# A change to a kernel

A Trainium2 kernel in raw Bass. Each change is traced through the code before it is run; then its result is given, and at the end why.

## The inputs

From the reference program:

~~~python
D_MODEL = 1024
BATCH = 1
SEQ = 512
DEPTH = 2
MLA_HEADS = 8
MLA_NOPE_DIM = 128
MLA_ROPE_DIM = 64
MLA_V_DIM = 128
MLA_Q_RANK = 384
MLA_KV_RANK = 256
ROPE_THETA = 10000.0
SWA_Q_HEADS = 16
SWA_KV_HEADS = 4
SWA_HEAD_DIM = 64
WINDOW = 128
REL_BUCKETS = 32
REL_MAX_DIST = 128
D_FF = 4 * D_MODEL
BLOCK = 128
LN_EPS = 1e-5
RMS_EPS = 1e-6
DEPTH_2 = 1
CONV_W = D_MODEL // 2
N_HEADS = 8
HEAD_DIM = (D_MODEL - CONV_W) // N_HEADS
ATTN_W = N_HEADS * HEAD_DIM
IN_COLS = 3 * CONV_W + 3 * ATTN_W
CONV_K = 3
D_FF_2 = 2816
PLE_DIM = 256
DILATED_PAIRS = ((128, 1), (512, 4), (2048, 16))
EPS = 1e-6
_drawn_inputs = setup_inputs
def setup_inputs(seed=0):
    out = dict(first_inputs(seed))
    for name, value in second_inputs(seed + 1).items():
        if name != "x":
            out[name + "_2"] = value
    return out
def setup_inputs(seed=0):
    import zlib
    import numpy as np
    out = dict(_drawn_inputs(seed))
    spreads = {}
    factors = {'mla_g_q': 8.0,
     'mla_g_kv': 8.0,
     'swa_sinks': 8.0,
     'rel_bias': 3.158,
     'conv_b_2': 8.0,
     'q_norm_g_2': 4.221,
     'k_norm_g_2': 4.064,
     'ffn_conv_b_2': 8.0,
     'g_ple_2': 21.594}
    for name, (base, spread) in spreads.items():
        noise = np.random.default_rng([zlib.crc32(name.encode()), seed]).standard_normal(out[name].shape)
        drawn = base * np.exp(spread * noise) if base else spread * noise
        out[name] = __import__('jax').numpy.asarray(drawn.astype(out[name].dtype))
    for name, factor in factors.items():
        out[name] = (out[name] * factor).astype(out[name].dtype)
    return out
~~~

## The kernel

This version passes the check below. Parts that the changes do not touch are left out, as marked.

~~~python
from contextlib import ExitStack
import numpy as np
import concourse.bass as bass
from concourse import mybir
ALU = mybir.AluOpType
ACT = mybir.ActivationFunctionType
F32 = mybir.dt.float32
F32R = mybir.dt.float32r
P = 128
T = 512
D = 1024
KT = D // P
BANK = 512
SLAB = 2048
ALPHA = float((2 * 2) ** 0.25)
LN_EPS, RMS_EPS = 1e-5, 1e-6
Q_RANK, KV_RANK = 384, 256
MLA_SCALE = float((128 + 64) ** -0.5)
HEAD_SCALE = 64.0 ** -0.5
# ... lines 20 to 24 left out
MLP0 = 15
SWA_KV = 47
SWA_Q = 49
SWA_OUT = 53
MLP1 = 57
CONV = 89
# ... lines 31 to 41 left out
SUM_READY = {"mla_q": 1, "mla_kv": 2, "ln": 2, "conv": 19, "ffn": 20, "ple": 21}
SQUARED = {"mix": 28, "conv": 32, "dil": 34, "ffn": 42, "ple": 46}
RSTD = {"mix": 1, "attn": 2, "ffn": 3, "ple": 4}
# ... lines 45 to 57 stand in the diff
    return slice(HALF * h, HALF * (h + 1))
def slab_width(g):
    if MLA_HALF <= g < MLA_OUT:
# ... lines 61 to 66 left out
VEC = {}
# ... lines 68 to 75 left out
LINE = 384
class Heads:
    def __init__(self, band):
        first = [max(0, i - 1) if band else 0 for i in range(4)]
        self.key0 = [f * P for f in first]
        self.tiles = [list(range(first[i], i + 1)) for i in range(4)]
        self.width = [len(t) * P for t in self.tiles]
        self.off = [sum(self.width[:i]) for i in range(4)]
# ... lines 84 to 94 left out
        self.groups = [[0, 1], [2, 3]] if band else [[0, 2], [1], [3]]
        self.order = [i for group in self.groups for i in group]
# ... lines 97 to 99 left out
CAUSAL, BAND = Heads(False), Heads(True)
def program(nc, slabs, x_t, ple_t, vecs, rel_bias, onehot, line_mask, rope, mats, causal, dilated, out):
    ctx = ExitStack()
    with ctx:
        def sem(name):
            return ctx.enter_context(nc.semaphore(name))
# ... lines 106 to 108 left out
        w_hi = [keep(f"w_hi{s}", [P, SLAB], F32R) for s in range(2)]
        w_lo = [keep(f"w_lo{s}", [P, SLAB], F32R) for s in range(2)]
        act_hi = keep("act_hi", [P, KT, T], F32R)
        act_lo = keep("act_lo", [P, KT, T], F32R)
        y = keep("y", [P, KT, T])
        with ExitStack() as shared:
            s_pt2_hi = shared.enter_context(nc.sbuf_tensor("s_pt2_hi", [P, BAND.total], F32R))
            s_pt2_lo = shared.enter_context(nc.sbuf_tensor("s_pt2_lo", [P, BAND.total], F32R))
# ... lines 117 to 119 left out
        ident, ones, ones64, swap = (mat[:, i, :] for i in range(4))
        eps = keep("eps", [P, 2])
        sum1 = keep("sum1", [P, T])
        sum2 = keep("sum2", [P, T])
        rstd = keep("rstd", [P, T])
        stat = keep("stat", [P, T])
# ... lines 126 to 132 left out
        rden = keep("rden", [P, 4 * 16])
        negsink = keep("negsink", [P, 16])
        ps = ctx.enter_context(nc.psum_tensor("ps", [P, 8, BANK], F32))
        floors = [0]
        def part(floor, *specs):
            made = []
            with ExitStack() as shared:
                if floor:
                    floors[0] += 1
                    shared.enter_context(nc.sbuf_tensor(f"floor{floors[0]}", [P, floor], F32))
# ... lines 143 to 159 left out
        strips, top_strips = part(top, ("strips", [P, SLAB], F32))
# ... lines 161 to 163 left out
        o_hi, o_lo, gap = part(0, ("o_hi", [P, KT, T], F32R), ("o_lo", [P, KT, T], F32R))
# ... lines 165 to 167 left out
        (sq_hi, sq_lo, sv_hi, sv_lo, s_prob, s_pt_hi, s_pt_lo, _) = part(
            top_strips, ("sq_hi", [P, 4, T], F32R), ("sq_lo", [P, 4, T], F32R), ("sv_hi", [P, 8, 3 * 64], F32R),
            ("sv_lo", [P, 8, 3 * 64], F32R), ("s_prob", [P, 2, BAND.total], F32), ("s_pt_hi", [P, BAND.total], F32R),
            ("s_pt_lo", [P, BAND.total], F32R))
# ... lines 172 to 188 left out
        s_pt_hi, s_pt_lo = (s_pt_hi, s_pt2_hi), (s_pt_lo, s_pt2_lo)
        bias_line = nc.dram_tensor("bias_line", (16, LINE), F32, kind="Internal").ap()
        bias_rows = nc.dram_tensor("bias_rows", (16, P, LINE), F32, kind="Internal").ap()
# ... lines 192 to 194 left out
        cast_hi, cast_lo = sem("cast_hi"), sem("cast_lo")
        slab_done = sem("slab_done")
        slab_read = sem("slab_read")
        act_ready = sem("act_ready")
# ... lines 199 to 205 left out
        half_done, half_read = sem("half_done"), sem("half_read")
# ... lines 207 to 211 left out
            sem("rope_in"), sem("rope_swapped"), sem("rope_out"), sem("rope_hi"), sem("rope_lo"))
        proj_hi = sem("proj_hi")
        relu_done, sqr_done, hid_split = sem("relu_done"), sem("sqr_done"), sem("hid_split")
        line_done, line_ready, line_stored, rows_stored = (sem("line_done"), sem("line_ready"),
                                                           sem("line_stored"), sem("rows_stored"))
        strips_landed = sem("strips_landed")
        v_zeroed, u_zeroed = sem("v_zeroed"), sem("u_zeroed")
        qk_sq, qk_full = sem("qk_sq"), sem("qk_full")
        dil_ready = sem("dil_ready")
        mix_sq, mix_hi = sem("mix_sq"), sem("mix_hi")
        conv_done, silu_done, ffh_done, ffh_hi = sem("conv_done"), sem("silu_done"), sem("ffh_done"), sem("ffh_hi")
# ... lines 223 to 226 left out
        class Attention:
            def __init__(self, name, heads, score_banks, trans_bank, ahead):
                self.h, self.score_banks, self.trans_bank, self.ahead = heads, score_banks, trans_bank, ahead
                self.scored = sem(name + "_scored")
                self.biased = sem(name + "_biased")
                self.exped = sem(name + "_exped")
                self.summed = sem(name + "_summed")
                self.normed = sem(name + "_normed")
                self.turned = sem(name + "_turned")
                self.turn_hi = sem(name + "_turn_hi")
                self.turn_lo = sem(name + "_turn_lo")
                self.mixed = sem(name + "_mixed")
# ... lines 239 to 247 stand in the diff
            return vec[:, at:at + 1]
        def f32(ap):
# ... lines 250 to 256 left out
        def banks(g):
            flip = MLA_OUT <= g < MLP0 or g >= MIX_OUT
            return 2 * ((g + flip) % 2)
        def by_halves(b):
# ... lines 261 to 266 stand in the diff
            return 4 if g - 2 in AFTER_NORM else banks(g)
        block = ctx.enter_context(nc.Block())
        @block.sync
        def _(sp):
# ... lines 271 to 278 left out
            with sp.Fori(1, SLABS // 2) as n:
                for s in range(2):
                    sp.wait_ge(cast_lo, n * 2 + (s - 1))
                    sp.dma_start(stage[s][:, :], slabs[bass.ds(n * 2 + s, 1)].rearrange("a p w -> p (a w)"))\
                      .then_inc(landed[s], 16)
        @block.gpsimd
# ... lines 285 to 302 stand in the diff
            nc.gpsimd.memset(gate[:, :, 0:2], 0.0).then_inc(u_zeroed, 1)
        @block.scalar
        def _(act):
# ... lines 306 to 310 left out
            def cast(g, more=0, width=None):
                if g >= SLABS:
                    return
                s, p, w = g % 2, place(g), width or slab_width(g)
                act.wait_ge(landed[s], 16 * (g // 2 + s) + more * 8)
                if g >= 2:
                    act.wait_ge(slab_done, place_free(g) + more)
                nc.scalar.activation(w_hi[p][:, 0:w], stage[s][:, 0:w], ACT.Copy).then_inc(cast_hi, 1)
# ... lines 319 to 325 left out
            def load_table(func):
                link(nc.scalar.activation(table_mark[:, :], eps[:, 0:1], func))
            def exps(a, prob, u, sink=None):
                h = a.h
                for k, i in enumerate(h.order):
                    n = 4 * (u % 16) + i
                    act.wait_ge(a.biased, 4 * u + k + 1)
                    part = prob[:, u % 2, h.off[i]:h.off[i] + h.width[i]]
                    nc.scalar.activation(part, part, ACT.Exp, scale=-1.0, bias=negmax[:, n:n + 1],
                                         accum_out=rowsum[:, n:n + 1]).then_inc(a.exped, 1)
                if sink is not None:
                    n = 4 * (u % 16)
                    nc.scalar.activation(sinkexp[:, n:n + 4], negmax[:, n:n + 4], ACT.Exp, bias=sink)\
                        .then_inc(a.exped, 1)
            def turn_hi(a, pt_hi, u):
                for n, w in enumerate(a.h.segments):
                    act.wait_ge(a.turned, a.nseg * u + n + 1)
                    if n == 0 and a is not swa and u:
                        act.wait_ge(a.mixed, u)
                    nc.scalar.activation(pt_hi[:, BANK * n:BANK * n + w], ps[:, a.trans_bank + n, 0:w],
                                         ACT.Copy).then_inc(a.turn_hi, 1)
# ... lines 347 to 384 left out
            for half in range(2):
# ... lines 386 to 412 left out
                for u in range(u0, u0 + 4):
                    if u < u0 + 3:
                        exps(mla, m_prob, u + 1)
                    turn_hi(mla, m_pt_hi, u)
                    if u > u0:
# ... lines 418 to 433 stand in the diff
                        act.wait_ge(half_read, 3 * n + j)
                    else:
# ... lines 436 to 438 left out
                def apply(h, pairs):
                    c = half_cols(h)
                    for p in pairs:
                        act.wait_ge(norm_z, 8 * n + 4 * h + p + 1)
                        for t in (2 * p, 2 * p + 1):
                            ins = nc.scalar.activation(y[:, t, c], y[:, t, c], ACT.Identity, bias=col(beta, t),
                                                       scale=col(gain, t))
# ... lines 446 to 467 left out
            def mlp(first, layer):
# ... lines 469 to 493 left out
                        cast(first + 8 + j + 2, r * 8)
                for j in range(4):
# ... lines 496 to 502 stand in the diff
            act.wait_ge(slab_done, g + 1)
            nc.scalar.activation(halves(swa_k_hi[:, :, :]), by_halves(banks(g)), ACT.Copy).then_inc(proj_hi, 1)
            cast(g + 3)
            act.wait_ge(slab_done, g + 2)
            for e in range(2):
# ... lines 508 to 546 stand in the diff
            layer_norm(MLP1 + 28, 3, "mlp_g1", "mlp_b1", True)
            for p in range(4):
                act.wait_ge(act_ready, LN_3 + 8 + 2 * p + 2)
# ... lines 550 to 662 left out
        def _(dve):
# ... lines 664 to 668 left out
            def split(dst, src, hi):
                return nc.vector.tensor_tensor(dst, src, f32(hi), ALU.subtract)
            def split_scaled(dst, src, scale, hi, op=ALU.mult):
                return nc.vector.scalar_tensor_tensor(dst, src, scale, f32(hi), op, ALU.subtract)
            def cast(g, more=0, width=None):
                if g >= SLABS:
                    return
                s, p, w = g % 2, place(g), width or slab_width(g)
                dve.wait_ge(cast_hi, g + 1 + more)
                split(w_lo[p][:, 0:w], stage[s][:, 0:w], w_hi[p][:, 0:w]).then_inc(cast_lo, 1)
# ... lines 679 to 682 left out
            def invert_root(name, width=4, at=0):
                v, s, r, q = (x[:, at:at + width] for x in (tok_v, tok_s, tok_r, tok_q))
                dve.wait_ge(std_ready, NORM[name])
                if name in ("mix", "attn", "ffn", "ple"):
                    dve.wait_ge(spread_done, NORM[name] - 1)
                link(nc.vector.reciprocal(r, s))
# ... lines 689 to 701 stand in the diff
                        nc.vector.tensor_tensor_reduce(
                            prob[:, u % 2, h.off[i]:h.off[i] + w], ps[:, at + bank, c:c + w], table(w),
# ... lines 704 to 711 stand in the diff
                                                 ALU.add))
# ... lines 713 to 720 stand in the diff
            def turn_lo(a, pt_hi, pt_lo, u):
                for n, w in enumerate(a.h.segments):
                    dve.wait_ge(a.turn_hi, a.nseg * u + n + 1)
                    split(pt_lo[:, BANK * n:BANK * n + w], ps[:, a.trans_bank + n, 0:w],
                          pt_hi[:, BANK * n:BANK * n + w]).then_inc(a.turn_lo, 1)
            def sums(tiles, squares, squared, first, last, with_mean):
                for dst, parts, wait in ((sum1, [y[:, t, :] for t in tiles], False), (sum2, squares, True)):
# ... lines 728 to 731 left out
                    if first and len(parts) == 2:
                        ins = nc.vector.tensor_tensor(dst[:, :], parts[0], parts[1], ALU.add)
                        parts = []
                    elif first:
                        ins = nc.vector.tensor_copy(dst[:, :], parts[0])
                        parts = []
                    for k, part in enumerate(parts):
                        ins = nc.vector.tensor_tensor(dst[:, :], dst[:, :], part, ALU.add)
# ... lines 740 to 745 left out
            def add(t, c, source, scaled):
                part = y[:, t:t + 2, c]
                if scaled:
                    return nc.vector.scalar_tensor_tensor(part, part, ALPHA, source, ALU.mult, ALU.add)
                return nc.vector.tensor_tensor(part, part, source, ALU.add)
# ... lines 751 to 763 stand in the diff
                        dve.wait_ge(half_done, 3 * n + j)
                    else:
                        dve.wait_ge(slab_done, g + 1)
                    add(2 * j, c, half_banks(banks(g), h), scaled).then_inc(slab_read if h else half_read, 1)
                def half_sums(h, j):
# ... lines 769 to 774 left out
                    ins = nc.vector.tensor_tensor(sum1[:, c], sum1[:, c], y[:, t + 1, c], ALU.add)
# ... lines 776 to 888 left out
            nc.vector.tensor_scalar(negsink[:, :], vec[:, VEC["sink"]:VEC["sink"] + 16], -1.0, None, ALU.mult)
# ... lines 890 to 974 left out
            dve.wait_ge(proj_hi, 12 + 1)
            split(halves(swa_k_lo[:, :, :]), by_halves(banks(g)), halves(swa_k_hi[:, :, :])).then_inc(slab_read, 1)
            cast(g + 3)
            dve.wait_ge(proj_hi, 12 + 2)
            for e in range(2):
                c = slice(128 * e, 128 * e + 64)
# ... lines 981 to 1023 stand in the diff
            for p in range(4):
                dve.wait_ge(sq_done, SQUARED["mix"] + p + 1)
                if p == 0:
                    ins = nc.vector.tensor_tensor(sum2[:, :], tmp[:, 0, 0, :], tmp[:, 0, 1, :], ALU.add)
                else:
                    link(nc.vector.tensor_tensor(sum2[:, :], sum2[:, :], tmp[:, p % 2, 0, :], ALU.add))
                    ins = nc.vector.tensor_tensor(sum2[:, :], sum2[:, :], tmp[:, p % 2, 1, :], ALU.add)
# ... lines 1031 to 1039 left out
            for i in range(2):
# ... lines 1041 to 1066 left out
                if i:
                    link(nc.vector.tensor_tensor(sum1[:, :], sum1[:, :], tmp[:, 1, 0, :], ALU.add))
                    nc.vector.tensor_tensor(sum1[:, :], sum1[:, :], tmp[:, 1, 1, :], ALU.add).then_inc(sum_ready, 1)
                else:
                    link(nc.vector.tensor_tensor(sum1[:, :], tmp[:, 1, 0, :], tmp[:, 1, 1, :], ALU.add))
            mean_squares("conv", 7, 2.0)
# ... lines 1073 to 1079 stand in the diff
                    nc.vector.scalar_tensor_tensor(yc[:, t, :], yc[:, t, :], col("g_oc", t), ps[:, 7, :],
                                                   ALU.mult, ALU.mult).then_inc(conv_done, 1)
                    dve.wait_ge(mix_hi, t + 1)
                    split(o_lo[:, t, :], yc[:, t, :], o_hi[:, t, :]).then_inc(act_ready, 1)
# ... lines 1084 to 1130 left out
                qk_full_out(1)
                qk_lo(1)
# ... lines 1133 to 1139 stand in the diff
                    bias(dil, d_prob, u, lambda w: strips[:, c + T - w:c + T])
                    divide(dil, d_prob, u)
                def dil_out(u):
                    r, t = 64 * (u % 2), u // 2
                    dve.wait_ge(sq_done, SQUARED["dil"] + u + 1)
                    ins = split_scaled(o_lo[r:r + 64, 4 + t, :], ps[r:r + 64, 6 + u % 2, :],
                                       vec[r:r + 64, VEC["g_oa"] + t:VEC["g_oa"] + t + 1],
                                       o_hi[r:r + 64, 4 + t, :]).then_inc(dil.out_read, 1)
                    if u % 2:
                        if t:
                            ins = nc.vector.tensor_tensor(sum2[:, :], sum2[:, :], stat[:, :], ALU.add)
                        else:
                            dve.wait_ge(tok_ready, NORM["mix"])
                            ins = nc.vector.tensor_copy(sum2[:, :], stat[:, :])
# ... lines 1154 to 1256 left out
        def _(pe):
            def product(out, l_hi, l_lo, r_hi, r_lo, start, stop, shared=False):
                mm = nc.tensor.matmul
                mm(out, l_lo, r_hi, start=start, stop=False, skip_group_check=shared)
                mm(out, l_hi, r_hi, start=False, stop=False, skip_group_check=shared)
                return mm(out, l_hi, r_lo, start=False, stop=stop, skip_group_check=shared)
# ... lines 1263 to 1278 left out
            def plain(g, kt=KT, hi=act_hi, lo=act_lo, ready=None, more=0, n=2, free=None):
                b = out_banks(g)
                gemm(g, [ps[:, b + m, :] for m in range(n)], kt, hi, lo, ready, more, free)
            def act_tiles(gen):
                return lambda k: pe.wait_ge(act_ready, gen + k + 1)
            def half_gemm(g, h, hi, lo, ready=None):
                s, bank, c = place(g), out_banks(g) + h, half_cols(h)
                pe.wait_ge(cast_lo, g + 1)
                for k in range(KT):
                    if ready:
                        ready(k)
                    for m in range(2):
                        w = (k * 2 + m) * P
                        last = product(ps[:, bank, HALF * m:HALF * (m + 1)], w_hi[s][:, w:w + P],
                                       w_lo[s][:, w:w + P], hi[:, k, c], lo[:, k, c], k == 0 and m == 0,
                                       k == KT - 1, True)
                return last
# ... lines 1296 to 1321 left out
            def between(steps, then=None):
                def ready(k):
                    if k in steps:
                        steps[k]()
                    if then:
                        then(k)
                return ready
            def score(a, u, operands, first):
                h, at = a.h, a.score_banks[u % 2]
                for m, group in enumerate(h.groups):
                    v = u - a.ahead
                    if v >= first:
                        read = 4 * v + sum(len(x) for x in h.groups[:m + 1])
                        pe.wait_ge(a.biased, read)
                    for i in group:
                        bank, c = h.place[i]
                        dst = ps[:, at + bank, c:c + h.width[i]]
                        parts = operands(u, i, slice(h.key0[i], h.key0[i] + h.width[i]))
# ... lines 1340 to 1345 stand in the diff
                for n in range(a.nseg):
                    if u:
                        pe.wait_ge(a.turn_lo, a.nseg * (u - 1) + n + 1)
                    for i, j, c in h.blocks(n):
                        need = h.order.index(i) + 1
# ... lines 1351 to 1360 stand in the diff
                    last.then_inc(a.turned, 1)
            def mix(a, u, bank, pt_hi, pt_lo, v_of, start=True, stop=True):
                for j, (reach, seg, c) in enumerate(a.h.keys):
                    pe.wait_ge(a.turn_lo, a.nseg * u + seg + 1)
                    c += BANK * seg
                    w = reach * P
                    last = product(ps[:, bank, j * P:j * P + w], *v_of(u, j), pt_hi[:, c:c + w], pt_lo[:, c:c + w],
                                   start and j == 0, stop and j == 3, True)
                if stop:
                    last.then_inc(a.mixed, 1)
# ... lines 1371 to 1461 left out
            def half_spread(n, h):
                pe.wait_ge(tok_ready, NORM[f"ln{n}{'ab'[h]}"])
                for i in range(2):
                    last = nc.tensor.matmul(ps[:, 5 + 2 * h, i * P:(i + 1) * P],
# ... lines 1466 to 1474 stand in the diff
                half_gemm(g + 2, 0, hi, lo).then_inc(half_done, 1)
                half_gemm(g, 1, hi, lo, between({5: lambda: half_stats(n, 0)})).then_inc(slab_done, 1)
                half_gemm(g + 1, 1, hi, lo, between({2: lambda: half_spread(n, 0)})).then_inc(slab_done, 1)
                pe.wait_ge(slab_read, g + 1)
                half_gemm(g + 2, 1, hi, lo).then_inc(slab_done, 1)
            def norm_tiles(gen, h):
                def ready(k):
                    if k % 2 == 0:
                        pe.wait_ge(act_ready, gen + 8 * h + k + 2)
# ... lines 1484 to 1515 left out
            def swa_operands(u, i, keys):
                t, q, r = (u // 2) % 4, slice(i * P, (i + 1) * P), 64 * (u % 2)
                return [(sq_hi[r:r + 64, t, q], sq_lo[r:r + 64, t, q], swa_k_hi[r:r + 64, u // 8, keys],
                         swa_k_lo[r:r + 64, u // 8, keys])]
            def swa_values(u, j):
# ... lines 1521 to 1534 stand in the diff
            values(g + 1, between({1: lambda: half_stats(1, 1)}), (0, 1))
            half_gemm(g + 2, 0, act_hi, act_lo, between({2: lambda: half_spread(1, 1)}))
            half_gemm(g, 1, act_hi, act_lo, norm_tiles(LN_1, 1)).then_inc(slab_done, 1)
# ... lines 1538 to 1564 stand in the diff
                token_sums(sum2, 6).then_inc(tok_sums, 1)
            after_norm(CONV, 3, LN_3, between({1: mix_sums, 5: lambda: spread("mix", 6).then_inc(spread_done, 1)}))
# ... lines 1567 to 1698 left out
    half = 32
# ... lines 1700 to 1706 left out
    heads = np.kron(np.eye(2), np.full((64, 64), 1.0 / 64))
# ... lines 1708 to 1741 left out
    for half in range(2):
# ... lines 1743 to 1755 left out
    order = head_order()
# ... lines 1757 to 1764 left out
    for half in range(2):
# ... lines 1766 to 1769 left out
    for before, count in ((0, FF_A), (FF_A, FF_B)):
# ... lines 1771 to 1786 left out
    parts = {"g_q": tiles(a["mla_g_q"][0]), "g_kv": tiles(a["mla_g_kv"][0]), "g_mix": tiles(a["g_mix_2"][0]),
             "conv_w": tiles(a["conv_w_2"][0]), "conv_b": tiles(a["conv_b_2"][0]),
             "qn_g": tiles(np.tile(a["q_norm_g_2"][0], 2)), "kn_g": tiles(np.tile(a["k_norm_g_2"][0], 2)),
             "g_oc": tiles(a["g_out_conv_2"][0]), "g_oa": tiles(a["g_out_attn_2"][0]),
             "g_ffn": tiles(a["g_ffn_2"][0]), "fconv_w": tiles(a["ffn_conv_w_2"][0]),
             "fconv_b": tiles(a["ffn_conv_b_2"][0]), "g_ple": tiles(a["g_ple_2"][0]),
# ... lines 1793 to 1798 left out
    for name, part in parts.items():
# ... lines 1800 to 1827 left out
~~~

## The check

Each version is built for the chip and then run in the instruction-level simulator with its race detector on. The run must end, and the outputs must be finite and agree with the reference within bounds. A version can fail by a data race, a semaphore race, a deadlock, NaN or inf, wrong values, a read of memory that it has not written, or a refusal by the build. The simulator fills memory that was never written with NaN and refuses most reads of bytes that still belong to an earlier tile. The race detector takes semaphore waits and drains, with what follows from them, as order. Queue order serves between TensorE's matmuls and transposes, except in the row-tile case below; on another engine it does not order a compute instruction's write after an earlier compute instruction's read, whatever the distance. It also counts as data races, when nothing orders them, two engines on one PSUM bank and 32-partition quadrant, reads included; two matmuls from different row tiles of one tiling mode into one bank and quadrant; and two Pool instructions in which different Q7 cores both read or both write the same 16 partitions, the cores being counted from each operand's start partition. A wait on an engine's compute instruction covers its earlier compute instructions. Most reads of SBUF or PSUM bytes last written under another tensor's name are refused, padding included.

## Change 1, to the kernel above

~~~diff
--- before.py
+++ after.py
@@ -45,13 +45,13 @@
 X_IN, MLA_O, LN_0, LN_1, SWA_O, LN_2, LN_3, MIX_Y, FFN_X, PLE_X = 0, 8, 16, 32, 48, 56, 72, 88, 96, 104
 HALF = T // 2
 AFTER_NORM = (MLP0, SWA_KV, MLP1, CONV)
-THIRDS = tuple(g + x for g in AFTER_NORM for x in (-1, 2))
+THIRDS = (MLP0 - 1, MLP0 + 2, SWA_KV - 1, SWA_KV + 2, MLP1 - 2, MLP1 + 1, CONV - 1, CONV + 2)
 def place(g):
     if g in THIRDS:
         return 2
     return (g + sum(g > n for n in THIRDS)) % 2
 def place_free(g):
-    if g + 1 in AFTER_NORM:
+    if g in THIRDS and g + 1 in AFTER_NORM:
         return g - 2
     return 1 + max(n for n in range(g) if place(n) == place(g))
 def half_cols(h):
@@ -239,9 +239,10 @@
                 self.out_hi = sem(name + "_out_hi")
                 self.out_read = sem(name + "_out_read")
                 self.nseg = len(heads.segments)
-        pool_normed = sem("pool_normed")
+        tile_done, tile_hi, tile_read = sem("tile_done"), sem("tile_hi"), sem("tile_read")
+        den_spread, den_copied = sem("den_spread"), sem("den_copied")
         mla = Attention("mla", CAUSAL, [0, 0], 3, 1)
-        swa = Attention("swa", BAND, [2, 0], 4, 2)
+        swa = Attention("swa", BAND, [0, 2], 4, 2)
         dil = Attention("dil", CAUSAL, [0, 0], 3, 1)
         def col(name, i=0):
             at = VEC[name] + i
@@ -261,6 +262,8 @@
             return ps[:, b:b + 2, :].rearrange("p h (m c) -> p m h c", m=2)
         def halves(ap3d):
             return ap3d.rearrange("p m (h c) -> p m h c", h=2)
+        def q_bank(j):
+            return 7 if j else 6
         def half_banks(b, h):
             return ps[:, b + h, :].rearrange("p (m c) -> p m c", m=2)
         def out_banks(g):
@@ -285,18 +288,9 @@
         def _(pool):
             nc.gpsimd.memset(eps[:, 0:1], LN_EPS).then_inc(eps_set, 1)
             nc.gpsimd.memset(eps[:, 1:2], RMS_EPS).then_inc(eps_set, 1)
-            def divide(u):
-                h = swa.h
-                for i in (2, 3):
-                    pool.wait_ge(swa.summed, u + 1)
-                    n = 4 * u + i
-                    part = s_prob[:, u % 2, h.off[i]:h.off[i] + h.width[i]]
-                    nc.gpsimd.tensor_scalar(part, part, rden[:, n:n + 1], None, ALU.mult).then_inc(pool_normed, 1)
             pool.wait_ge(slab_done, SWA_KV + 1)
             for v in (sv_hi, sv_lo):
                 nc.gpsimd.memset(v[:, :, 64:128].bitcast(F32), 0.0).then_inc(v_zeroed, 1)
-            for u in range(16):
-                divide(u)
             pool.wait_ge(act_ready, LN_3 + 1)
             nc.gpsimd.memset(u_pad[:, :, 0:2], 0.0).then_inc(u_zeroed, 1)
             pool.wait_ge(act_ready, FFN_X + 1)
@@ -418,16 +412,21 @@
                         mla_out(u - 1)
                 cast(g + 5)
                 mla_out(u0 + 3)
-            def load_bias(half):
-                act.dma_start(strips[:, :].rearrange("p (h j) -> p h j", h=8),
-                              bass.AP(bias_rows.tensor, 8 * half * P * LINE + P - 1,
-                                      [[LINE - 1, P], [P * LINE, 8], [1, 2 * P]])).then_inc(strips_landed, 16)
+            def load_bias(u, heads):
+                at = 2 * P * (u % 8)
+                act.dma_start(strips[:, at:at + 2 * P * heads].rearrange("p (h j) -> p h j", h=heads),
+                              bass.AP(bias_rows.tensor, u * P * LINE + P - 1,
+                                      [[LINE - 1, P], [P * LINE, heads], [1, 2 * P]])).then_inc(strips_landed, 16)
             def layer_norm(first, n, gain, beta, last=False):
+                if first == SWA_OUT:
+                    cast(first + 3)
                 act.wait_ge(slab_read, first + 1)
                 nc.scalar.activation(tmp[:, 0, :, :], y[:, 0:2, :], ACT.Square).then_inc(sq_done, 1)
-                cast(first + 2)
+                if first != SWA_OUT:
+                    cast(first + 2)
                 load_table(ACT.Sqrt)
-                cast(first + 3)
+                if first != SWA_OUT:
+                    cast(first + 3)
                 def squares(h, j):
                     c = half_cols(h)
                     if h == 0:
@@ -496,7 +495,7 @@
                     up(first + 24 + j, j, 0, 16 * layer + 12)
             layer_norm(MLA_OUT, 0, "mix_g0", "mix_b0")
             act.wait_ge(rows_stored, 16)
-            load_bias(0)
+            load_bias(0, 8)
             mlp(MLP0, 0)
             layer_norm(MLP0 + 28, 1, "mlp_g0", "mlp_b0")
             g = SWA_KV
@@ -508,39 +507,49 @@
                 ins = nc.scalar.activation(sv_hi[:, :, 128 * e:128 * e + 64], head_values(g + 1, e), ACT.Copy)
             ins.then_inc(proj_hi, 1)
             cast(g + 4)
-            for half in range(2):
-                g = SWA_Q + 2 * half
-                if half:
-                    act.wait_ge(swa.biased, 32)
-                    load_bias(1)
-                for p in range(2):
-                    b = out_banks(g + p)
-                    act.wait_ge(slab_done, g + p + 1)
-                    if half == 0 and p == 0:
-                        nc.scalar.activation(halves(sq_hi[:, 0:2, :]), by_halves(b), ACT.Copy, scale=HEAD_SCALE)\
-                            .then_inc(proj_hi, 1)
-                    else:
-                        nc.scalar.activation(sq_hi[:, 2 * p:2 * p + 2, :], ps[:, b:b + 2, :], ACT.Copy,
-                                             scale=HEAD_SCALE).then_inc(proj_hi, 1)
-                    if p == 0:
-                        if half:
-                            cast(g + 2)
-                        load_table(ACT.Exp)
-                u0 = 8 * half
-                for u in (u0, u0 + 1):
-                    exps(swa, s_prob, u, col("sink", u))
-                def swa_out(t):
-                    act.wait_ge(swa.mixed, t + 1)
-                    nc.scalar.activation(o_hi[:, t, :], ps[:, 6 + t % 2, :], ACT.Copy).then_inc(swa.out_hi, 1)
-                for u in range(u0, u0 + 8):
-                    turn_hi(swa, s_pt_hi[u % 2], u)
-                    if u + 2 < u0 + 8:
-                        exps(swa, s_prob, u + 2, col("sink", u + 2))
-                    if u % 2 == 0 and u > u0:
-                        swa_out(u // 2 - 1)
-                cast(g + 3)
-                swa_out(u0 // 2 + 3)
-            act.wait_ge(swa.biased, 64)
+            act.wait_ge(slab_done, SWA_Q + 1)
+            nc.scalar.activation(halves(sq_hi[:, 0:2, :]), by_halves(out_banks(SWA_Q)), ACT.Copy, scale=HEAD_SCALE)\
+                .then_inc(proj_hi, 1)
+            load_table(ACT.Exp)
+            def q_hi(j):
+                if j % 2 == 0:
+                    act.wait_ge(tile_done, j // 2 + 1)
+                else:
+                    act.wait_ge(slab_done, SWA_Q + 1 + j // 2 + 1)
+                nc.scalar.activation(sq_hi[:, (j + 2) % 4, :], ps[:, q_bank(j), :], ACT.Copy, scale=HEAD_SCALE)\
+                    .then_inc(tile_hi, 1)
+            def swa_out(t):
+                act.wait_ge(swa.out_read, t + 1)
+                nc.scalar.activation(o_hi[:, t, :], (stat, rstd)[t % 2][:, :], ACT.Copy).then_inc(swa.out_hi, 1)
+            exps(swa, s_prob, 0, col("sink", 0))
+            q_hi(0)
+            exps(swa, s_prob, 1, col("sink", 1))
+            for p in range(8):
+                if p in (1, 3):
+                    act.wait_ge(swa.biased, 16 if p == 1 else 32)
+                    load_bias(8 if p == 1 else 12, 4)
+                turn_hi(swa, s_pt_hi[0], 2 * p)
+                if p != 1 and p <= 5:
+                    q_hi(p or 1)
+                if p:
+                    swa_out(p - 1)
+                turn_hi(swa, s_pt_hi[1], 2 * p + 1)
+                if p < 7:
+                    exps(swa, s_prob, 2 * p + 2, col("sink", 2 * p + 2))
+                act.wait_ge(den_spread, p + 1)
+                nc.scalar.activation((sum1, sum2)[p % 2][:, :], ps[:, 4, :], ACT.Copy).then_inc(den_copied, 1)
+                if p < 7:
+                    exps(swa, s_prob, 2 * p + 3, col("sink", 2 * p + 3))
+                if p == 1:
+                    cast(SWA_Q + 3)
+                elif p == 3:
+                    cast(SWA_OUT)
+                elif p == 5:
+                    cast(SWA_OUT + 1)
+                elif p == 6:
+                    act.wait_ge(swa.biased, 64)
+                    cast(SWA_OUT + 2)
+            swa_out(7)
             act.dma_start(strips[:, :], dilated[0]).then_inc(strips_landed, 16)
             layer_norm(SWA_OUT, 2, "mix_g1", "mix_b1")
             mlp(MLP1, 1)
@@ -689,13 +698,16 @@
                 link(nc.vector.scalar_tensor_tensor(q, r, -0.5, r, ALU.mult, ALU.mult))
                 link(nc.vector.tensor_tensor(q, q, v, ALU.mult))
                 nc.vector.scalar_tensor_tensor(r, q, 1.5, r, ALU.add, ALU.mult).then_inc(tok_ready, 1)
+            def scored_before(a, u, m):
+                n = len(a.h.groups)
+                return n * (u - u % 2) + 2 * m + u % 2 if a is swa else n * u + m
             def bias(a, prob, u, table, floor=None):
                 h, at = a.h, a.score_banks[u % 2]
                 if u >= 2:
                     dve.wait_ge(a.turned, a.nseg * (u - 1))
                 k = 0
                 for m, group in enumerate(h.groups):
-                    dve.wait_ge(a.scored, len(h.groups) * u + m + 1)
+                    dve.wait_ge(a.scored, scored_before(a, u, m) + 1)
                     for i in group:
                         bank, c = h.place[i]
                         w, n = h.width[i], 4 * (u % 16) + i
@@ -704,8 +716,8 @@
                             -1.0, HUGE if floor is None else floor, ALU.add, ALU.min,
                             negmax[:, n:n + 1]).then_inc(a.biased, 1)
                         k += 1
-            def divide(a, prob, u, sink=False):
-                h, n = a.h, 4 * (u % 16)
+            def invert_sum(a, u, sink=False):
+                n = 4 * (u % 16)
                 if sink:
                     dve.wait_ge(a.exped, 5 * u + 5)
                     link(nc.vector.tensor_tensor(rowsum[:, n:n + 4], rowsum[:, n:n + 4], sinkexp[:, n:n + 4],
@@ -713,8 +725,11 @@
                 else:
                     dve.wait_ge(a.exped, 4 * u + 4)
                 nc.vector.reciprocal(rden[:, n:n + 4], rowsum[:, n:n + 4]).then_inc(a.summed, 1)
+            def divide(a, prob, u):
+                h, n = a.h, 4 * (u % 16)
+                invert_sum(a, u)
                 dve.wait_ge(a.summed, u + 1)
-                for i in h.order[:2 if sink else 4]:
+                for i in h.order:
                     part = prob[:, u % 2, h.off[i]:h.off[i] + h.width[i]]
                     nc.vector.tensor_scalar(part, part, rden[:, n + i:n + i + 1], None, ALU.mult)\
                         .then_inc(a.normed, 1)
@@ -751,13 +766,17 @@
             def add_out(g, t, more=0, scaled=False):
                 b = banks(g)
                 dve.wait_ge(slab_done, g + 1 + more)
-                add(t, slice(0, T), ps[:, b:b + 2, :], scaled).then_inc(slab_read, 1)
+                source = ps[:, 2:8:5, :] if g == SWA_OUT else ps[:, b:b + 2, :]
+                add(t, slice(0, T), source, scaled).then_inc(slab_read, 1)
             def layer_norm(first, n, scaled=False, last=False):
                 add_out(first, 0, scaled=scaled)
+                if first == SWA_OUT:
+                    cast(first + 3)
                 dve.wait_ge(slab_read, first + 1)
                 sums([0, 1], [tmp[:, 0, k, :] for k in range(2)], 7 * n + 1, True, False, True)
-                cast(first + 2)
-                cast(first + 3)
+                if first != SWA_OUT:
+                    cast(first + 2)
+                    cast(first + 3)
                 def add_half(h, j):
                     g, c = first + j, half_cols(h)
                     if h == 0:
@@ -981,43 +1000,56 @@
                 ins = split(sv_lo[:, :, c], head_values(g + 1, e), sv_hi[:, :, c])
             ins.then_inc(slab_read, 1)
             cast(g + 4)
-            for half in range(2):
-                g = SWA_Q + 2 * half
-                for p in range(2):
-                    b = out_banks(g + p)
-                    dve.wait_ge(proj_hi, 14 + 2 * half + p + 1)
-                    if half == 0 and p == 0:
-                        for m in range(2):
-                            ins = split_scaled(sq_lo[:, m, :].rearrange("p (h c) -> p h c", h=2),
-                                               by_halves(b)[:, m, :, :], HEAD_SCALE,
-                                               sq_hi[:, m, :].rearrange("p (h c) -> p h c", h=2))
-                        ins.then_inc(slab_read, 1)
-                    else:
-                        split_scaled(sq_lo[:, 2 * p:2 * p + 2, :], ps[:, b:b + 2, :], HEAD_SCALE,
-                                     sq_hi[:, 2 * p:2 * p + 2, :]).then_inc(slab_read, 1)
-                    if half and p == 0:
-                        cast(g + 2)
-                dve.wait_ge(strips_landed, 16 * (half + 1))
-                u0 = 8 * half
-                def swa_bias(u):
-                    c = 2 * P * (u % 8)
-                    bias(swa, s_prob, u, lambda w: strips[:, c + 2 * P - w:c + 2 * P], negsink[:, u:u + 1])
-                swa_bias(u0)
-                swa_bias(u0 + 1)
-                divide(swa, s_prob, u0, True)
-                def swa_out(t):
-                    dve.wait_ge(swa.out_hi, t + 1)
-                    split(o_lo[:, t, :], ps[:, 6 + t % 2, :], o_hi[:, t, :]).then_inc(act_ready, 1)
-                for u in range(u0, u0 + 8):
-                    if u + 1 < u0 + 8:
-                        divide(swa, s_prob, u + 1, True)
-                    turn_lo(swa, s_pt_hi[u % 2], s_pt_lo[u % 2], u)
-                    if u + 2 < u0 + 8:
-                        swa_bias(u + 2)
-                    if u % 2 == 0 and u > u0:
-                        swa_out(u // 2 - 1)
-                cast(g + 3)
-                swa_out(u0 // 2 + 3)
+            dve.wait_ge(proj_hi, 12 + 3)
+            for m in range(2):
+                ins = split_scaled(sq_lo[:, m, :].rearrange("p (h c) -> p h c", h=2),
+                                   by_halves(out_banks(SWA_Q))[:, m, :, :], HEAD_SCALE,
+                                   sq_hi[:, m, :].rearrange("p (h c) -> p h c", h=2))
+            ins.then_inc(slab_read, 1)
+            def q_lo(j):
+                t = (j + 2) % 4
+                dve.wait_ge(tile_hi, j + 1)
+                split_scaled(sq_lo[:, t, :], ps[:, q_bank(j), :], HEAD_SCALE, sq_hi[:, t, :])\
+                    .then_inc(slab_read if j % 2 else tile_read, 1)
+            def swa_bias(u):
+                c = 2 * P * (u % 8)
+                bias(swa, s_prob, u, lambda w: strips[:, c + 2 * P - w:c + 2 * P], negsink[:, u:u + 1])
+            def swa_divide(p):
+                dve.wait_ge(den_copied, p + 1)
+                nc.vector.tensor_tensor((stat, rstd)[p % 2][:, :], ps[:, 6, :], (sum1, sum2)[p % 2][:, :], ALU.mult)\
+                    .then_inc(swa.out_read, 1)
+            def swa_out(t):
+                dve.wait_ge(swa.out_hi, t + 1)
+                split(o_lo[:, t, :], (stat, rstd)[t % 2][:, :], o_hi[:, t, :]).then_inc(act_ready, 1)
+            dve.wait_ge(strips_landed, 16)
+            swa_bias(0)
+            swa_bias(1)
+            q_lo(0)
+            for p in range(8):
+                turn_lo(swa, s_pt_hi[0], s_pt_lo[0], 2 * p)
+                if p != 1 and p <= 5:
+                    q_lo(p or 1)
+                if p:
+                    swa_out(p - 1)
+                turn_lo(swa, s_pt_hi[1], s_pt_lo[1], 2 * p + 1)
+                invert_sum(swa, 2 * p, True)
+                invert_sum(swa, 2 * p + 1, True)
+                if p in (3, 5):
+                    dve.wait_ge(strips_landed, 16 * (p // 2 + 1))
+                if p < 7:
+                    swa_bias(2 * p + 2)
+                swa_divide(p)
+                if p < 7:
+                    swa_bias(2 * p + 3)
+                if p == 1:
+                    cast(SWA_Q + 3)
+                elif p == 3:
+                    cast(SWA_OUT)
+                elif p == 5:
+                    cast(SWA_OUT + 1)
+                elif p == 6:
+                    cast(SWA_OUT + 2)
+            swa_out(7)
             layer_norm(SWA_OUT, 2, scaled=True)
             mlp(MLP1, 1)
             layer_norm(MLP1 + 28, 3, last=True)
@@ -1073,7 +1105,7 @@
             invert_root("conv")
             for half in range(2):
                 g = DIL_HALF + 3 * half
-                n = 18 + 3 * half
+                n = 15 + 3 * half
                 parts = ((dq_hi, dq_lo, tmp[:, 0, :, :], HEAD_SCALE, "qn_g"),
                          (dk_hi, dk_lo, k_raw[:, :, :], 1.0, "kn_g"))
                 def conv_out(t):
@@ -1133,7 +1165,7 @@
                 dve.wait_ge(dil_ready, 3 * half + 1)
                 v_out()
                 v_lo()
-                dve.wait_ge(strips_landed, 16 * (half + 3))
+                dve.wait_ge(strips_landed, 16 * (half + 4))
                 u0 = 4 * half
                 def dil_bias(u):
                     c = T * (u % 4)
@@ -1340,6 +1372,18 @@
                         for x, part in enumerate(parts):
                             last = product(dst, *part, x == 0, x == len(parts) - 1)
                     last.then_inc(a.scored, 1)
+            def score_pair(u, operands):
+                h = swa.h
+                for m, group in enumerate(h.groups):
+                    for i in group:
+                        bank, c = h.place[i]
+                        outs = [ps[:, swa.score_banks[w % 2] + bank, c:c + h.width[i]] for w in (u, u + 1)]
+                        parts = [operands(w, i, slice(h.key0[i], h.key0[i] + h.width[i]))[0] for w in (u, u + 1)]
+                        for x, (l, r) in enumerate(((1, 2), (0, 2), (0, 3))):
+                            last = [nc.tensor.matmul(o, part[l], part[r], start=x == 0, stop=x == 2)
+                                    for o, part in zip(outs, parts)]
+                    for ins in last:
+                        ins.then_inc(swa.scored, 1)
             def turn(a, u, prob):
                 h = a.h
                 waited = 0
@@ -1351,10 +1395,8 @@
                         if need > waited:
                             if a is not swa:
                                 pe.wait_ge(a.normed, 4 * u + need)
-                            elif need <= 2:
-                                pe.wait_ge(a.normed, 2 * u + need)
                             else:
-                                pe.wait_ge(pool_normed, 2 * u + need - 2)
+                                pe.wait_ge(a.exped, 5 * u + need)
                             waited = need
                         k = h.off[i] + j * P - h.key0[i]
                         last = nc.tensor.transpose(ps[:, a.trans_bank + n, c:c + P], prob[:, u % 2, k:k + P], ident)
@@ -1466,9 +1508,9 @@
                                             tok_r[:, 2 * h + i:2 * h + i + 1].broadcast_to([P, P]), ident,
                                             start=True, stop=True)
                 last.then_inc(spread_done, 1)
-            def before_norm(g, n, hi, lo):
+            def before_norm(g, n, hi, lo, ready=None):
                 pe.wait_ge(slab_read, g - 1)
-                half_gemm(g, 0, hi, lo).then_inc(half_done, 1)
+                half_gemm(g, 0, hi, lo, ready).then_inc(half_done, 1)
                 pe.wait_ge(slab_read, g)
                 half_gemm(g + 1, 0, hi, lo).then_inc(half_done, 1)
                 pe.wait_ge(half_read, 3 * n + 1)
@@ -1521,14 +1563,43 @@
                 x, c = 2 * j + u // 8, 64 * (u % 2)
                 return sv_hi[:, x, c:c + P], sv_lo[:, x, c:c + P]
             def swa_mix(u):
-                t = u // 2
-                if u % 2 == 0 and t >= 2:
-                    pe.wait_ge(act_ready, SWA_O + t - 1)
-                mix(swa, u, 6 + t % 2, s_pt_hi[u % 2], s_pt_lo[u % 2], swa_values, u % 2 == 0, u % 2 == 1)
-            def swa_turn(u):
-                turn(swa, u, s_prob)
-                if u % 8:
-                    swa_mix(u - 1)
+                if u == 0:
+                    pe.wait_ge(tile_read, 1)
+                elif u % 2 == 0:
+                    pe.wait_ge(swa.out_read, u // 2)
+                mix(swa, u, 6, s_pt_hi[u % 2], s_pt_lo[u % 2], swa_values, u % 2 == 0, u % 2 == 1)
+            def spread_sums(p):
+                pe.wait_ge(swa.summed, 2 * p + 2)
+                for i in range(4):
+                    for e in range(2):
+                        n = 4 * (2 * p + e) + i
+                        last = nc.tensor.matmul(ps[64 * e:64 * e + 64, 4, i * P:(i + 1) * P],
+                                                rden[:, n:n + 1].broadcast_to([P, 64]), ident, start=True, stop=True)
+                last.then_inc(den_spread, 1)
+            def tile_steps(g, m, bank, steps, hi, lo, ready=None):
+                for k in steps:
+                    if ready:
+                        ready(k)
+                    c = (k * 2 + m) * P
+                    last = product(ps[:, bank, :], w_hi[place(g)][:, c:c + P], w_lo[place(g)][:, c:c + P],
+                                   hi[:, k, :], lo[:, k, :], k == 0, k == KT - 1)
+                return last
+            def q_free(j):
+                if j % 2:
+                    pe.wait_ge(slab_read, SWA_Q + 1 + j // 2 + 1)
+                else:
+                    pe.wait_ge(tile_read, j // 2 + 1)
+            def q_steps(j, steps):
+                g, m = SWA_Q + 1 + j // 2, j % 2
+                if 0 in steps:
+                    if j >= 2:
+                        q_free(j - 1)
+                    pe.wait_ge(cast_lo, g + 1)
+                last = tile_steps(g, m, q_bank(j), steps, act_hi, act_lo)
+                if 7 in steps:
+                    last.then_inc(slab_done if m else tile_done, 1)
+            def out_steps(m, steps):
+                return tile_steps(SWA_OUT, m, 2 if m else 7, steps, o_hi, o_lo, act_tiles(SWA_O))
             g = SWA_KV
             pe.wait_ge(half_read, 3 * 1 + 3)
             half_gemm(g, 0, act_hi, act_lo, norm_tiles(LN_1, 0))
@@ -1538,27 +1609,52 @@
             values(g + 1, None, (2, 3))
             half_gemm(g + 2, 1, act_hi, act_lo).then_inc(slab_done, 1)
             pe.wait_ge(v_zeroed, 2)
-            for half in range(2):
-                g = SWA_Q + 2 * half
-                if half:
-                    pe.wait_ge(swa.biased, 32)
-                if half:
-                    plain(g, ready=between({1: lambda: swa_turn(7), 4: lambda: swa_mix(7)}))
-                plain(g + 1)
-                pe.wait_ge(slab_read, g + 1)
-                u0 = 8 * half
-                score(swa, u0, swa_operands, u0)
-                pe.wait_ge(slab_read, g + 2)
-                score(swa, u0 + 1, swa_operands, u0)
-                for u in range(u0, u0 + 7):
-                    turn(swa, u, s_prob)
-                    if u + 2 < u0 + 8:
-                        score(swa, u + 2, swa_operands, u0)
-                    if u > u0:
-                        swa_mix(u - 1)
-            pe.wait_ge(swa.biased, 64)
-            plain(SWA_OUT, hi=o_hi, lo=o_lo, ready=between({2: lambda: swa_turn(15), 6: lambda: swa_mix(15)}, act_tiles(SWA_O)))
-            before_norm(SWA_OUT + 1, 2, o_hi, o_lo)
+            q_steps(0, range(4))
+            pe.wait_ge(slab_read, SWA_Q + 1)
+            score_pair(0, swa_operands)
+            q_steps(0, range(4, 8))
+            q_steps(1, range(5))
+            for p in range(8):
+                if p:
+                    pe.wait_ge(den_copied, p)
+                turn(swa, 2 * p, s_prob)
+                if p == 0:
+                    q_steps(1, range(5, 8))
+                elif 2 <= p <= 5:
+                    q_steps(p, range(5, 8))
+                elif p == 7:
+                    pe.wait_ge(swa.biased, 64)
+                    out_steps(1, range(3))
+                turn(swa, 2 * p + 1, s_prob)
+                if p < 7:
+                    pe.wait_ge(swa.biased, 4 * (2 * p + 2))
+                    if p:
+                        q_free(p - 1)
+                    score_pair(2 * p + 2, swa_operands)
+                if 1 <= p <= 4:
+                    q_steps(p + 1, range(3))
+                elif p == 5:
+                    q_free(5)
+                    pe.wait_ge(cast_lo, SWA_OUT + 1)
+                    out_steps(0, range(3))
+                elif p == 6:
+                    out_steps(0, (5,))
+                elif p == 7:
+                    out_steps(1, range(3, 6))
+                swa_mix(2 * p)
+                swa_mix(2 * p + 1)
+                spread_sums(p)
+                if 1 <= p <= 4:
+                    q_steps(p + 1, range(3, 5))
+                elif p == 5:
+                    out_steps(0, range(3, 5))
+                elif p == 7:
+                    out_steps(0, (6,))
+                    out_steps(1, (6,))
+            def last_heads():
+                out_steps(0, (7,))
+                out_steps(1, (7,)).then_inc(slab_done, 1)
+            before_norm(SWA_OUT + 1, 2, o_hi, o_lo, between({7: last_heads}))
             mlp(MLP1, 2, LN_2)
             def mix_sums():
                 pe.wait_ge(mix_sq, 4)
~~~

### Trace

1. Hunks in order.
 - `THIRDS`/`place_free`: weight slot 2 goes to slabs 55 and 58 in place of 56 and 59.
 - Semaphores: `pool_normed` goes; `tile_done/hi/read` and `den_spread/den_copied` come; swa score banks become [0, 2].
 - `q_bank`: bank 6 for j=0, else 7.
 - Pool: its divide is removed.
 - ACT: `load_bias(u, heads)`, the `layer_norm` casts and the swa loop are rewritten.
 - DVE: `scored_before`, `invert_sum`, `add_out` with `ps[:, 2:8:5, :]`, a new swa loop, and constants 15 and `half + 4`.
 - PE: `score_pair`, `turn`, `swa_mix` in bank 6, `spread_sums` in bank 4, tile-wise gemms and `last_heads`.

2. Slots. Thirds are 14, 17, 46, 49, 55, 58, 88, 91. So place(50..57) = 0,1,0,1,0,2,1,0, and 58 has 2, 59 has 1. `before_norm(54)` needs 54, 55, 56 in slots 0, 2, 1, which are distinct. `place_free`: 55 → 50 (after 49), 56 → 54, 57 → 55, 58 → 56. Each is one past the previous owner, so the weights do not overwrite one another.

3. Does anything else share slot 2? `s_pt2_hi` and `s_pt2_lo` are entered in a local `ExitStack`, so their bytes go to later tensors. Which ones, lines 117 to 119 do not show. Formerly slab 56 waited `slab_done` 54, after all swa mixes; slab 55 now waits only 50 and is cast at p=6, before `turn_hi(swa, s_pt_hi[1], 15)`. If `w_hi[2]` lies over them, p=7 overwrites weights and the later read of slab 55 is refused. The alias is not printed, so this remains a risk, not a finding.

4. Score order. `score_pair(u)` issues both heads per block; even u has rows 0-63 and banks 0-1, odd u rows 64-127 and banks 2-3. Different row tiles therefore keep to different banks. Increments go (u, m0), (u+1, m0), (u, m1), (u+1, m1). `scored_before` gives u=0: 0, 2; u=1: 1, 3; u=2: 4, 6. With `+1` these match. The next pair waits `swa.biased` at 4*(2p+2), covering heads 2p and 2p+1, so bank reuse is ordered.

5. Bank 4. Slab 49 is read out before `slab_read` reaches 50, and the first turn follows that wait. `swa_mix` waits `turn_lo` of both heads before `spread_sums(p)` writes bank 4; the next turn waits `den_copied` p + 1. `spread_sums` gives each head 64 output partitions, and every matmul is a complete start/stop group, so cleared bits lose no sum. That closes.

6. Banks 6 and 7. Tile j=0 uses 6 and is released by `tile_read` 1 before mix 0; later mixes wait `swa.out_read`. Tiles 1..5 use 7, with `q_free(j-1)` before each of tiles 2..5. Tile 5 finishes slab 52 in p=5, then `q_free(5)` waits `slab_read` 53 before `out_steps(0)`. Bank 2 for `out_steps(1)` opens at `swa.biased` 64. `ps[:, 2:8:5, :]` names banks 2 and 7, in the order of m=1 and m=0. That puts m=1 against `y[:, 0]`, so is m mapped the other way? `2 if m else 7` says m=0 is bank 7, m=1 bank 2. The source has m=1 first, so `y[:, 0:2]` would receive the two tiles exchanged unless slab 53's packing was in that order. Before, `plain` put m in bank b+m with `add_out` reading b, b+1 into t=0, 1.

7. Packing check: host code for slab order is largely left out, and no printed host line changes. With the host unchanged, m=0 was y tile 0 in the old code (`gemm(g, [ps[:, b + m, :] ...])`, `add(t, ... ps[:, b:b + 2, :])`). The new code adds m=1 to tile 0 and m=0 to tile 1. The slab layout `(k * 2 + m) * P` in `tile_steps` is the one `half_gemm` uses, so nothing there swaps it back. The gemm body is in omitted lines 1263 to 1278, but `half_gemm` has the same index for the same kind of slab. The residual after SWA would then hold output tiles 0 and 1 exchanged: finite, wrong values.

8. Counters. `proj_hi` ends at 12+2+1 = 15, so `n = 15 + 3 * half` fits. Strip loads are now three, 16, 32, 48, then dilated 64 and 80: `16 * (half + 4)` fits. `exped` is five per head; exps order is 0, 1, 2, ..., as `5 * u + need` expects.

9. Are strip loads ordered among themselves? Load 2 is issued at ACT p=1 after `swa.biased` 16, load 3 at p=3 after `swa.biased` 32. DVE waits `strips_landed` 32 only at p=3, before `swa_bias(8)`. `swa.biased` 32 comes from `swa_bias(7)` at DVE p=2, which has waited only 16. No ACT wait requires 32 before load 3 is issued. So loads 2 and 3 can be in flight together, and increments of load 3 can help meet the wait for 32. The Trainium skill's DMA page warns of exactly this: two DMAs in flight on one semaphore let the wait pass before the earlier has landed. Old `load_bias(1)` followed heads that had consumed load 0, so it had no such overlap. This is a semaphore race by the printed lines.

10. Is the column use sound otherwise? Load 2 overwrites heads 0-3's columns after 16 biases; load 3 columns 4-7 after 32. Those WAR orders close.

11. Deadlock. At p=0 PE waits `exped`, DVE turns follow `turn_hi`, and `tile_hi` 1 precedes `q_lo(0)`. PE p=7 runs steps 0-5 of tile m=1, then mixes, spreads, and takes step 6, needing `act_ready` for t=6 from `swa_out(6)` at DVE p=7, which follows `turn_lo(14)`. Step 7 comes in `last_heads` after `swa_out(7)`. Nothing circular appears. Removed Pool waits leave with `pool_normed`.

12. Weighing. The reversed tile pair in step 7 is wrong on every schedule if the unprinted gemm keeps the usual m order, but it shows only when outputs are compared. The unordered load 3 in step 9 stands on printed lines alone and is met earlier, at p=3, when the detector sees a wait for 32 that two DMAs' increments can meet. The possible slot-2 overlay comes later. The forecast is a semaphore race on `strips_landed`.

Verdict before the run: it fails with a semaphore race (chance of passing: 22 in 100).

### Result

The version failed with a semaphore race.

~~~text
SemaphoreRace: DVE (I-2727) waits for semaphore $153 strips_landed >= 32, which can be met by Activation (I-750) (incremented it to 32) and also by Activation (I-817) (incremented it to 48): on hardware the wait may pass after either.
~~~

## Trying a fix

Step 9 found it: Activation's third load (I-817, to 48) is unordered with the DVE wait for 32 that I-750 should meet. Ordering loads at issue cures this. Step 7's exchanged tiles are mended too, and slab 55's cast is moved later for the risk in step 3.

~~~diff
--- before.py
+++ after.py
@@ -527,4 +527,5 @@
             for p in range(8):
                 if p in (1, 3):
+                    act.wait_ge(strips_landed, 16 if p == 1 else 32)
                     act.wait_ge(swa.biased, 16 if p == 1 else 32)
                     load_bias(8 if p == 1 else 12, 4)
@@ -549,6 +550,6 @@
                 elif p == 6:
                     act.wait_ge(swa.biased, 64)
-                    cast(SWA_OUT + 2)
             swa_out(7)
+            cast(SWA_OUT + 2)
             act.dma_start(strips[:, :], dilated[0]).then_inc(strips_landed, 16)
             layer_norm(SWA_OUT, 2, "mix_g1", "mix_b1")
@@ -1048,7 +1049,6 @@
                 elif p == 5:
                     cast(SWA_OUT + 1)
-                elif p == 6:
-                    cast(SWA_OUT + 2)
             swa_out(7)
+            cast(SWA_OUT + 2)
             layer_norm(SWA_OUT, 2, scaled=True)
             mlp(MLP1, 1)
@@ -1600,5 +1600,5 @@
                     last.then_inc(slab_done if m else tile_done, 1)
             def out_steps(m, steps):
-                return tile_steps(SWA_OUT, m, 2 if m else 7, steps, o_hi, o_lo, act_tiles(SWA_O))
+                return tile_steps(SWA_OUT, 1 - m, 2 if m else 7, steps, o_hi, o_lo, act_tiles(SWA_O))
             g = SWA_KV
             pe.wait_ge(half_read, 3 * 1 + 3)
~~~

Load 3 now follows the increments that the wait for 32 counts. Banks 2 and 7 receive tiles 0 and 1, as `add_out` reads them. Slab 55 is cast after `swa.out_read` 8, which follows the last mix, and `last_heads` does not need it, so no cycle appears. The main risks are the unprinted `gemm` order, the left-out allocations and further races in the new pair loop. Chance of passing: 72 in 100.

The patched version passed the check.

The run confirms that the patched version ends, without a race, with agreeing values; it was not run on a chip. The wait for 32 before load 3 cures the fault, giving up the overlap of loads 2 and 3. The added wait for 16 before load 2 brings no new order, since the wait for `swa.biased` 16 already follows the DVE wait for `strips_landed` 16. Moving slab 55's cast adds order that this fault did not need, gives up its early issue, and rests on a guess at left-out lines. Neither that hunk nor `1 - m` was tested alone.

## Why change 1 failed

For a wait for at least a count, an increment that the wait does not count is safe when it is ordered after the wait, or after the increments that the wait counts. Load 3's was ordered after neither. The Trainium skill's DMA page gives the reason: two DMAs in flight can fill one count together. A chip could read stale strips in `swa_bias(8)`. Formerly `load_bias(1)` followed a DVE wait that `load_bias(0)` had met.

The trace in hindsight. Step 9 decided it, and its numbers recount correctly.

Steps 6 and 7 found a second slip by the printed lines: m=1 in bank 2 is added to `y[:, 0]`. Step 7 leaned on the left-out gemm body. The patched version has `1 - m` and agrees with the reference; wrong values from the old line alone were not run.

Step 3 rested on left-out lines about where `w_hi[2]` lies. The patched version moved slab 55's cast past the last mix, so its run neither confirms nor rules out that overlay. It also ends, which agrees with step 11, where nothing circular was found.

To carry over. When several DMAs share one semaphore and a wait counts the earlier ones but not a later one, check that the later one's increments are ordered after that wait or after the increments that it counts. DMAs that every wait counts together need no order among themselves. A wait on consumers of an older load gives no such order where those consumers come before that wait, as `swa_bias(7)` does here before the wait for 32.
